# A change to a kernel

A Trainium2 kernel in Tile. Each change is traced through the code before it is run; then its result is given, and at the end why.

## The inputs

From the reference program:

~~~python
D_MODEL = 1024
BATCH = 1
SEQ = 1024
DEPTH = 2
GRID_W = 64
CTX_LEN = 256
MIX_WIDTH = D_MODEL
N_MIXERS = 4
GROUP_WIDTH = MIX_WIDTH // N_MIXERS
HEAD_DIM = 64
RWKV_HEADS = GROUP_WIDTH // HEAD_DIM
DECAY_LORA = 64
ICLR_LORA = 64
GATE_LORA = 128
READ_COLS = GATE_LORA + GROUP_WIDTH
STATE_COLS = 2 * GROUP_WIDTH + 2 * DECAY_LORA + 2 * ICLR_LORA
RWKV_COLS = READ_COLS + STATE_COLS
POOL_WINDOWS = (2, 4, 8, 16)
POOL_GROUP_DIM = GROUP_WIDTH // len(POOL_WINDOWS)
FOURIER_GROUPS = 4
FOURIER_GROUP_DIM = GROUP_WIDTH // FOURIER_GROUPS
CONV_WIDTH = 31
N_IN = RWKV_COLS + GROUP_WIDTH + GROUP_WIDTH + 2 * GROUP_WIDTH
D_FF = -(-8 * D_MODEL // (3 * 256)) * 256
RMS_EPS = 1e-6
GN_EPS = 64e-5
LN_EPS = 1e-5
POS_BASE = 10000.0
kernel_name = 'hybrid_rwkv7_pool_fnet_conformer_dit'
~~~

The reference program's inputs, by name, type and shape:

~~~text
x: float32 [1, 1024, 1024]
c: float32 [1, 1024]
ctx: float32 [1, 256, 1024]
c_ctx: float32 [1024]
w_mod: float32 [2, 1024, 6144]
b_mod: float32 [2, 6144]
norm1_g: float32 [2, 1024]
norm2_g: float32 [2, 1024]
w_in: float32 [2, 1024, 2176]
w_out: float32 [2, 1024, 1024]
rwkv_mu_prev: float32 [2, 1152]
rwkv_mu_next: float32 [2, 1152]
rwkv_w0: float32 [2, 2, 256]
rwkv_w2: float32 [2, 2, 64, 256]
rwkv_a0: float32 [2, 2, 256]
rwkv_a2: float32 [2, 2, 64, 256]
rwkv_g2: float32 [2, 128, 256]
rwkv_k_k: float32 [2, 256]
rwkv_k_a: float32 [2, 256]
rwkv_r_k: float32 [2, 4, 64]
rwkv_gn_w: float32 [2, 256]
rwkv_gn_b: float32 [2, 256]
pool_w: float32 [2, 4, 64, 64]
pool_scale: float32 [2, 256]
fourier_w: float32 [2, 256, 256]
conv_dw_w: float32 [2, 31, 256]
conv_dw_b: float32 [2, 256]
conv_ln_g: float32 [2, 256]
conv_ln_b: float32 [2, 256]
conv_pw: float32 [2, 256, 256]
ffn_w_in: float32 [2, 1024, 5632]
ffn_w_out: float32 [2, 2816, 1024]
final_norm_g: float32 [1024]
~~~

## The kernel

This version passes the check below. Parts that the changes do not touch are left out, as marked.

~~~python
import math
from contextlib import contextmanager
import numpy as np
import concourse.bass as bass
from concourse import mybir
F32 = mybir.dt.float32
F32R = mybir.dt.float32r
AF = mybir.ActivationFunctionType
ALU = mybir.AluOpType
PSUM = bass.MemoryType.PSUM
DRAM = bass.MemoryType.DRAM
L = 2
D = 1024
T = 1024
TC = 256
NK = 8
NIN = 17
G = 256
NFF = 22
GRID_W = 64
TBS = [("x", 0, 512), ("x", 512, 512), ("c", 0, 256)]
EC = math.exp(-0.5)
PASS = 1e-3 / 2.4
GAPS = 14
MLAG = 3
CLAG = (4, 1, 2)
TAPS = 8
PREPG = 8
WRING = 3
F2 = 8
M2 = 4
T2 = 73
SPRI = 1000
OLAG = 4
SIDEP = 2
MODP = 2
MODPE = ((3, 0), (5, 0))
MK = 7
FR = "c2"
FILL = ((2.6, 1.2, 0.9), (2.3, 1.0, 0.9))
LA = 2
NC = 14
ORD = (1, 0)
OFILL = (1.0, 0.3, 0.8, 1.0)
LOP = (0, 2, 4)
SPV = ("11", "T1", "T2")
FF2 = ((0, 4), (4, 8), (8, 12), (12, 16), (16, 18), (18, 22))
POOL_W = (2, 4, 8, 16)
CB_GL, CB_R, CB_K, CB_V, CB_W, CB_A, CB_POOL, CB_FOUR, CB_CA, CB_CB = 0, 1, 3, 5, 7, 8, 9, 11, 13, 15
PV = [("n1g", 8), ("n2g", 8), ("bmod", 48), ("mup", 9), ("mun", 9), ("w0", 4), ("a0", 4), ("kk", 2), ("ka", 2),
      ("rk", 2), ("gnw", 2), ("gnb", 2), ("psc", 2), ("dwb", 2), ("lng", 2), ("lnb", 2), ("dww", 62)]
PV_OFF, _o = {}, 0
for _n, _w in PV:
    PV_OFF[_n] = _o
    _o += _w
PV_N = _o
CV = [("ident", 128), ("ones", 128), ("blk", 128), ("hs", 512), ("mask", 128), ("c64", 128), ("s64", 128), ("pinv", 2),
      ("pedge", 32), ("eps", 4), ("altcol", 2), ("tinit", 256)]
CV_OFF, _o = {}, 0
for _n, _w in CV:
    CV_OFF[_n] = _o
    _o += _w
CV_N = _o
def tile_hybrid_dit(tc, I, out, dbg=None, nlayers=L):
    nc = tc.nc
    from contextlib import ExitStack
    es = ExitStack()
    with es:
        cpool = es.enter_context(tc.tile_pool(name="cpool", bufs=1))
        big = es.enter_context(tc.tile_pool(name="big", bufs=1))
        pps = es.enter_context(tc.tile_pool(name="pps", bufs=1, space=PSUM))
        dr = es.enter_context(tc.tile_pool(name="dr", bufs=1, space=DRAM))
        K = _Kernel(tc, nc, cpool, big, pps, dr, I, out, dbg)
        K.run(nlayers)
class _Kernel:
    NB = {"t2": T2, "f2": F2, "c2": 10, "cp": 2, "m2": M2, "ps": 2, "pb": 2, "pc": 2, "pf": 2}
    NG = 2
    def __init__(s, tc, nc, cpool, big, pps, dr, I, out, dbg):
        s.tc, s.nc, s.cpool, s.big, s.pps, s.dr, s.I, s.out, s.dbg = tc, nc, cpool, big, pps, dr, I, out, dbg
        s.n = s.ngp = s.ndense = 0
        s.lo_eng = nc.vector
    def nm(s, base):
        s.n += 1
        return f"{base}{s.n}"
    def t2(s, dt=F32, tag="t2"):
        return s.big.tile([128, 512], dt, tag=tag, name=s.nm(tag + "_"), bufs=s.NB[tag])
    def f2(s, dt=F32):
        return s.t2(dt, "f2")
    def g(s):
        return s.big.tile([128, 128], F32, tag="g", name=s.nm("g_"), bufs=s.NG)
    def gg(s):
        return s.big.tile([128, 256], F32, tag="gg", name=s.nm("gg_"), bufs=2)
    def ps(s, tag="ps"):
        return s.pps.tile([128, 512], F32, tag=tag, name=s.nm(tag + "_"), bufs=s.NB[tag])
    def gps(s):
        s.ngp += 1
        return s.ps(("ps", "pc", "pb")[s.ngp % 3])
    def rows(s, nrow, segs, tag="t2"):
        res = [[None, None, None] for _ in range(nrow)]
        for r in res:
            if "x" in segs:
                r[0], r[1] = s.t2(tag=tag), s.t2(tag=tag)
        if "c" in segs:
            for a in range(0, nrow, 2):
                t = s.t2(tag=tag)
                for b in range(min(2, nrow - a)):
                    res[a + b][2] = t[:, b * 256:(b + 1) * 256]
        return res
    def act_row(s, segs):
        r = [None, None, None]
        for i, (seg, o, n) in enumerate(TBS):
            if seg not in segs:
                continue
            if seg == "x":
                r[i] = (s.t2(F32R), s.t2(F32R))
            else:
                t = s.t2(F32R)
                r[i] = (t[:, 0:256], t[:, 256:512])
        return r
    def mm(s, o, l, r, start, stop):
        s.nc.tensor.matmul(o, l, r, start=start, stop=stop)
    @contextmanager
    def ahead(s, by):
        s.tc.cur_priority -= by
        yield
        s.tc.cur_priority += by
    def dump(s, name, ap, off=0):
        if s.dbg and name in s.dbg:
            w = ap.shape[-1]
            s.nc.sync.dma_start(s.dbg[name][:, off:off + w], ap)
    def lab(s, x):
        s.label = x
        if s.dbg is not None:
            s.dbg.setdefault("_labs", []).append((s.nc.cur_bb.bb.instructions[-1].name, x))
    def consts(s):
        nc = s.nc
        s.fg = s.cpool.tile([128, 8], F32, name="fg")
        s.cc = s.cpool.tile([128, 8, 2], F32, name="cc")
        nc.sync.dma_start(s.cc, s.I["cc"])
        s.sc = s.cpool.tile([128, 8, 2], F32, name="sc")
        nc.scalar.activation(s.sc, s.cc, AF.Silu)
        s.pv = [s.cpool.tile([128, PV_N], F32, name=f"pv{l}") for l in range(L)]
        cv = s.cpool.tile([128, CV_N], F32, name="cv")
# ... lines 144 to 148 left out
        s.mod = [s.cpool.tile([128, 2, 48], F32, name=f"mod{l}") for l in range(L)]
        s.dv = []
        for l in range(L):
            d = s.cpool.tile([128, 85], F32, name=f"dv{l}")
            t = s.cpool.tile([128, 9], F32, name=f"dvt{l}")
# ... lines 154 to 161 left out
        s.A = [s.cpool.tile([128, 2, 2, 8], F32, name=f"A{l}") for l in range(L)]
    def P(s, l, n, j=None):
        o = PV_OFF[n]
        w = dict(PV)[n]
        return s.pv[l][:, o:o + w] if j is None else s.pv[l][:, o + j:o + j + 1]
    def mod_tile(s, l, j, half, k, tag):
        w = s.t2(tag=tag if l or j > 1 or k < MK else "m2")
        s.nc.sync.dma_start(w, s.I["wmod"][l, 2 * j + half, k // 2][:, (k % 2) * 512:(k % 2 + 1) * 512])
        return w
    def mod_done(s, l, j, half, pt, nt):
        nc = s.nc
        o = j * 8 + half * 4
        nc.vector.tensor_tensor(
            s.mod[l][:, 0:nt, o:o + 4],
            pt[:, 0:4 * nt].rearrange("p (b t) -> p t b", t=nt),
            s.P(l, "bmod")[:, o:o + 4].unsqueeze(1).broadcast_to([128, nt, 4]), ALU.add)
        if j in (1, 4):
            ni = 0 if j == 1 else 1
            g = s.P(l, "n1g" if ni == 0 else "n2g")
            for t in range(nt):
                nc.vector.scalar_tensor_tensor(s.A[l][:, t, ni, half * 4:half * 4 + 4], s.mod[l][:, t, o:o + 4], 1.0,
                                               g[:, half * 4:half * 4 + 4], ALU.add, ALU.mult)
    def mod_pe(s, l, j, half, tag="m2"):
        nc = s.nc
        s.lab("mod")
        ps = s.ps("pf")
        for k in range(8):
            s.mm(ps[0:2, :], s.sc[:, k, :], s.mod_tile(l, j, half, k, tag), k == 0, k == 7)
            yield 2048 * PASS
        row = s.t2(tag=tag)
        nc.scalar.copy(row[0:2, :], ps[0:2, :])
        yield 1
        pt = s.ps("pf")
        for b in range(4):
            s.mm(pt[:, 2 * b:2 * b + 2], row[0:2, b * 128:(b + 1) * 128], s.C["ident"][0:2, 0:2], True, True)
        s.mod_done(l, j, half, pt, 2)
        yield 2048 * PASS
    def mod_sum(s, l, j, half, dve, lag=0, tag="t2", atag=None):
        nc = s.nc
        nt = 1 if l == L - 1 and j > 1 else 2
        acc = [s.t2(tag=atag or tag) for _ in range(nt)]
        for k in range(8):
            s.lab("mod")
            w = s.mod_tile(l, j, half, k, tag)
            for t in range(nt):
                sc = s.sc[:, k, t:t + 1]
                if dve and k:
                    nc.vector.scalar_tensor_tensor(acc[t], w, sc, acc[t], ALU.mult, ALU.add)
                elif dve:
                    nc.vector.tensor_scalar(acc[t], w, sc, None, ALU.mult)
                elif k:
                    x = s.t2(tag=tag)
                    nc.scalar.activation(x, w, AF.Copy, scale=sc)
                    nc.gpsimd.tensor_tensor(acc[t], acc[t], x, ALU.add)
                else:
                    nc.scalar.activation(acc[t], w, AF.Copy, scale=sc)
            yield
        for _ in range(lag):
            yield 1
        s.lab("mod")
        pt = s.ps("pf")
        for b in range(4):
            for t in range(nt):
                s.mm(pt[:, nt * b + t:nt * b + t + 1], acc[t][:, b * 128:(b + 1) * 128], s.C["ones"][:, 0:1], True, True)
        s.mod_done(l, j, half, pt, nt)
    def mod_step(s):
        s.nmod += 1
        if s.nmod % MODP == 0:
            for m in list(s.mods):
                x = next(m, 0)
                if x == 0:
                    s.mods.remove(m)
                elif x is None:
                    break
    def wsplit(s, raw, tag="f2", eng=None):
        hi, lo = [s.t2(F32R, tag)[:, :raw.shape[-1]] for _ in range(2)]
        s.split(raw, hi, lo, eng)
        return hi, lo
    def wload(s, src, lo=0, hi=1024, tag="f2", eng=None, rtag="m2"):
        r = []
        for o in range(lo, hi, 512):
            w = min(512, hi - o)
            raw = s.t2(tag=rtag)[:, :w]
            s.nc.sync.dma_start(raw, src[:, o:o + w])
            hl = s.wsplit(raw, tag, eng)
            r += [tuple(x[:, i * 128:(i + 1) * 128] for x in hl) for i in range(w // 128)]
        return r
    def wload2(s, src, cb, f0):
        raw = s.t2(tag="m2")
        s.nc.sync.dma_start(raw.rearrange("p (c n) -> p c n", c=2),
                            src[cb:cb + 2, :, f0 * 128:f0 * 128 + 256].rearrange("c p n -> p c n"))
        hl = s.wsplit(raw)
        return [[tuple(x[:, (2 * c + i) * 128:(2 * c + i + 1) * 128] for x in hl) for i in range(2)] for c in range(2)]
    def gemm(s, ps, w, acts, n):
        last = len(acts) - 1
        for i, ((wh, wl), (ah, al)) in enumerate(zip(w, acts)):
            s.mm(ps[:, :n], wh, ah, i == 0, False)
            s.mm(ps[:, :n], wh, al, False, False)
            s.mm(ps[:, :n], wl, ah, False, i == last)
    def split(s, src, hi, lo, eng=None):
        s.nc.scalar.copy(hi, src)
        (eng or s.lo_eng).tensor_tensor(lo, src, hi.bitcast(F32), ALU.subtract)
    def rstd_g(s, parts, n, nch, epscol, heads, ptag, tiles):
# ... lines 265 to 284 left out
        r = tiles(len(parts))
        nc.scalar.activation(r[:, :w], ps[:, :w], AF.Sqrt, bias=s.C["eps"][:, epscol:epscol + 1], scale=1.0 / nch)
        nc.vector.reciprocal(r[:, :w], r[:, :w])
        yield
        yield
        ps = s.ps(ptag)
# ... lines 291 to 293 left out
    def rstd(s, *a):
        g = s.rstd_g(*a)
        while True:
            try:
                next(g)
            except StopIteration as e:
                return e.value
    def norm_r(s, h, tb, tag="ps", sq="t2"):
        return s.rstd([h[k][tb] for k in range(NK)], TBS[tb][2], D, 0, False, tag, lambda j: s.t2(tag=sq))
    def norm_tb(s, l, ni, h, tb, act, r=None):
        if r is None:
            r = s.norm_r(h, tb)
        for _ in s.norm_g(l, ni, h, tb, act, r):
            pass
    def norm_g(s, l, ni, h, tb, act, r):
        nc = s.nc
        t = 0 if TBS[tb][0] == "x" else 1
        shj = 0 if ni == 0 else 3
        for k in range(NK):
            hi, lo = act[k][tb]
            sh = s.mod[l][:, t, shj * 8 + k:shj * 8 + k + 1]
            xn = s.t2(tag="c2")[:, :lo.shape[-1]]
            nc.vector.scalar_tensor_tensor(xn, h[k][tb], s.A[l][:, t, ni, k:k + 1], r, ALU.mult, ALU.mult)
            nc.scalar.activation(hi, xn, AF.Identity, bias=sh)
            nc.vector.scalar_tensor_tensor(lo, xn, sh, hi.bitcast(F32), ALU.add, ALU.subtract)
            yield k
    def shift(s, l, cb, u, o):
        nc = s.nc
        mp, mn, c0 = s.P(l, "mup", cb), s.P(l, "mun", cb), s.dv[l][:, cb:cb + 1]
        for tb, (seg, _, n) in enumerate(TBS):
            if u[tb] is None:
                continue
            nc.scalar.activation(o[tb], u[tb], AF.Identity, scale=c0)
            nc.vector.scalar_tensor_tensor(o[tb][:, 1:n], u[tb][:, 0:n - 1], mp, o[tb][:, 1:n], ALU.mult, ALU.add)
            nc.vector.scalar_tensor_tensor(o[tb][:, 0:n - 1], u[tb][:, 1:n], mn, o[tb][:, 0:n - 1], ALU.mult, ALU.add)
        if u[0] is not None:
            nc.vector.scalar_tensor_tensor(o[1][:, 0:1], u[0][:, 511:512], mp, o[1][:, 0:1], ALU.mult, ALU.add)
            nc.vector.scalar_tensor_tensor(o[0][:, 511:512], u[1][:, 0:1], mn, o[0][:, 511:512], ALU.mult, ALU.add)
    def dense(s, l, cb, acts, segs, tag="pf"):
        w = s.wload(s.I["win"][l, cb])
        s.u = u = s.rows(1, segs)[0]
        for tb in range(3):
            if u[tb] is not None:
                yield from s.dense_tb(w, u, acts, tb, tag)
    def dense_tb(s, w, u, acts, tb, tag):
        n = TBS[tb][2]
        ps = s.ps(tag)
# ... lines 341 to 347 left out
                if i == NK - 1:
                    s.nc.scalar.copy(u[tb], ps[:, :n])
                yield n * 6 * PASS
    def first(s, l):
        F = _Rwkv()
        F.w = [s.wload(s.I["win"][l, cb], tag="t2" if l else "f2", rtag="m2" if l else FR) for cb in (CB_W, CB_A)]
        F.u = [s.rows(1, ("x", "c"))[0] for _ in range(2)]
        return F
    def first_tb(s, F, acts, tb):
        s.lab("first")
        for b in range(2):
            for _ in s.dense_tb(F.w[b], F.u[b], acts, tb, "pf"):
                pass
    def spill(s, rows, dst):
        for tb, (_, o, n) in enumerate(TBS):
            if rows[tb] is not None:
                s.nc.sync.dma_start(dst[:, 512 * tb:512 * tb + n], rows[tb])
    def conv1(s, l, R, acts, segs, tag):
        nc = s.nc
        R.hc = []
        for b in range(2):
            s.lab("conv1")
            yield from s.dense(l, CB_CA + b, acts, segs, tag)
            ua = s.u
            yield from s.dense(l, CB_CB + b, acts, segs, tag)
            for tb in range(3):
                if ua[tb] is not None:
                    nc.scalar.activation(s.u[tb], s.u[tb], AF.Tanh, scale=0.5)
                    nc.vector.scalar_tensor_tensor(ua[tb], s.u[tb], 1.0, ua[tb], ALU.add, ALU.mult)
            d = s.dr.tile([128, 1280], F32, name=s.nm("hc"))
            s.spill(ua, d)
            R.hc.append(d)
        R.conv1 = True
    def rest(s, l, R, acts, segs):
        nc = s.nc
        R.pu, R.eo = [], {}
        for b in range(2):
            s.lab("v")
            yield from s.dense(l, CB_V + b, acts, ("x", "c"))
            s.spill(s.shifted(l, CB_V + b, s.u, ("x", "c")), R.rows["v"][:, b, :])
        for b in range(2):
            s.lab("pool1")
            yield from s.dense(l, CB_POOL + b, acts, segs)
            d = s.dr.tile([128, 1280], F32, name=s.nm("pu"))
            s.spill(s.u, d)
            R.pu.append(d)
        R.pool1 = True
        for b in range(2):
            s.lab("four1")
            yield from s.dense(l, CB_FOUR + b, acts, segs)
            s.four1(R, b, s.u, segs)
        s.lab("gate")
        yield from s.dense(l, CB_GL, acts, R.segs_r)
        o = s.shifted(l, CB_GL, s.u, R.segs_r)
        for a in o:
            if a is not None:
                nc.scalar.activation(a, a, AF.Tanh, scale=0.5)
                nc.gpsimd.tensor_scalar(a, a, 0.5, 0.5, ALU.mult, ALU.add)
        s.spill(o, R.gl)
    BLOCKS = [("x", 0, 352), ("x", 352, 352), ("x", 704, 320), ("c", 0, 256)]
    def window(s, src, seg, o, m, halo, tag):
        n, base = (1024, 0) if seg == "x" else (256, 1024)
        w = s.t2(tag=tag)
        lo, hi = max(o - halo, 0), min(o + m + halo, n)
        a, b = lo - o + halo, hi - o + halo
        if a:
            s.nc.gpsimd.memset(w[:, 0:a], 0.0)
        if b < m + 2 * halo:
            s.nc.gpsimd.memset(w[:, b:m + 2 * halo], 0.0)
        s.nc.sync.dma_start(w[:, a:b], src[:, base + lo:base + hi])
        return w
    def conv2(s, l, R, segs, swB, ymix):
        nc = s.nc
        while not R.conv1:
            yield
        for seg, o, m in s.BLOCKS:
            if seg not in segs:
                continue
            a2 = []
            for b in range(2):
                s.lab("conv2")
                w = s.window(R.hc[b], seg, o, m, 15, "c2")
                a, g = s.t2(tag="c2")[:, :m], s.t2(tag="c2")[:, :m]
                tap = lambda j: s.dv[l][:, 23 + b * 31 + j:24 + b * 31 + j]
                nc.vector.tensor_scalar(a, w[:, 15:15 + m], tap(15), s.P(l, "dwb", b), ALU.mult, ALU.add)
                nc.scalar.activation(g, w[:, 14:14 + m], AF.Copy, scale=tap(14))
                yield
                rest = [j for j in range(31) if j not in (14, 15)]
                for q, j in enumerate(rest):
                    if q % 5 in (1, 3):
                        t_ = s.t2(tag="cp")[:, :m]
                        nc.scalar.activation(t_, w[:, j:j + m], AF.Copy, scale=tap(j))
                        nc.gpsimd.tensor_tensor(g, g, t_, ALU.add)
                    else:
                        nc.vector.scalar_tensor_tensor(a, w[:, j:j + m], tap(j), a, ALU.mult, ALU.add)
                    if q % TAPS == TAPS - 1:
                        yield
                nc.vector.tensor_tensor(a, a, g, ALU.add)
                a2.append(a)
            s.weave.start(s.conv3(l, seg, o, m, a2, swB, ymix), tail=True)
    def conv3(s, l, seg, o, m, a2, swB, ymix):
        nc = s.nc
        for _ in range(CLAG[0]):
            yield
        s.lab("conv3")
        ps = s.ps()
# ... lines 454 to 458 left out
        for _ in range(CLAG[1]):
            yield
        tl = [sq, s.t2(tag="c2")[:, :m], s.t2(tag="c2")[:, :m]]
        r = yield from s.rstd_g(a2, m, G, 1, False, "ps", lambda j: tl[j])
        for b in range(2):
            nc.vector.tensor_tensor(a2[b], a2[b], r, ALU.mult)
            nc.scalar.activation(a2[b], a2[b], AF.Silu, bias=s.P(l, "lnb", b), scale=s.P(l, "lng", b))
        for _ in range(CLAG[2]):
            yield
# ... lines 468 to 474 left out
    def ystore(s, k, o, y, ymix):
        s.nc.sync.dma_start(ymix[k][:, o:o + y.shape[-1]], y)
        s.dump(f"y{k}", y, o)
    def pool(s, l, R, segs, swA, ymix):
        nc = s.nc
        while not R.pool1:
            yield
        for b in range(2):
            for seg, o, m_ in s.BLOCKS:
                if seg not in segs:
                    continue
                s.lab("pool")
                n = 1024 if seg == "x" else 256
                W = m_ + 16
# ... lines 489 to 508 left out
                for e, t in ((0, 0), (1, n - 8)):
                    if not o <= t < o + m_:
                        continue
                    t -= o
# ... lines 513 to 518 left out
                s.mm(ps[:, :m_], swA[1][:, 256 + b * 128:256 + (b + 1) * 128], d[:, :m_], True, True)
                nc.scalar.activation(tot[:, :m_], ps[:, :m_], AF.Identity, scale=s.P(l, "psc", b))
                s.ystore(2 + b, (0 if seg == "x" else 1024) + o, tot[:, :m_], ymix)
    def four1(s, R, b, u, segs):
        nc = s.nc
        for seg in segs:
            H = 512 if seg == "x" else 128
            a0, a1 = (u[0], u[1]) if seg == "x" else (u[2][:, 0:128], u[2][:, 128:256])
            ev, od = s.t2()[:, :H], s.t2()[:, :H]
            nc.scalar.copy(ev[:, 0:1], a0[:, 0:1])
            nc.scalar.copy(od[:, 0:1], a1[:, 0:1])
            nc.vector.tensor_tensor(ev[:, 1:H], a0[:, 1:H], a1[:, H - 1:0:-1], ALU.add)
            nc.vector.tensor_tensor(od[:, 1:H], a0[:, 1:H], a1[:, H - 1:0:-1], ALU.subtract)
            R.eo[seg, b] = e = s.dr.tile([128, 2 * H], F32, name=s.nm("eo"))
            nc.sync.dma_start(e[:, 0:H], ev)
            nc.sync.dma_start(e[:, H:2 * H], od)
    def four2(s, R, segs, swB, ymix):
# ... lines 536 to 540 left out
            ps = s.ps("pf")
# ... lines 542 to 545 left out
        for seg in segs:
            s.lab("four2")
            n = 1024 if seg == "x" else 256
            H = n // 2
# ... lines 550 to 556 left out
            ps = s.ps("pf")
# ... lines 558 to 565 left out
            for ti in range(nt):
                ps = s.ps("pf")
# ... lines 568 to 574 left out
                yield 1.7
            altr = s.t2(tag="m2")
            nc.sync.dma_start(altr[0:1, 0:H], s.I["alt" + seg])
            ac = 0 if seg == "x" else 1
            altcol = s.C["altcol"][:, ac:ac + 1]
            ps = s.ps("pf")
# ... lines 581 to 588 left out
            for part in range(2):
                pb = [s.ps("pf"), s.ps("pf")]
                for ti in range(nt):
                    tab = s.t2(tag="m2")
                    nc.sync.dma_start(tab[:, :H], s.I["dft" + seg][ti][:, part * H:(part + 1) * H])
                    for b in range(2):
# ... lines 595 to 597 left out
                for b in range(2):
# ... lines 599 to 616 left out
                    else:
                        s.ystore(4 + b, 1024, yt[:, 0:256], ymix)
    def shifted(s, l, cb, u, segs):
        o = s.rows(1, segs)[0]
        s.shift(l, cb, u, o)
        return o
    def rwkv1(s, l, R, first, acts, segs, segs_r, swA, ymix, start):
        nc = s.nc
        both = ("x", "c")
        R.l, R.segs_r, R.swA, R.ymix = l, segs_r, swA, ymix
        R.store, R.rings = {}, {}
        R.rows = {n: s.dr.tile([128, 2, 1280], F32, name=s.nm("rw")) for n in ("wa", "k", "kn", "r", "v")}
        R.gl = s.dr.tile([128, 1280], F32, name=s.nm("rw"))
        def weave(g):
            for _ in g:
                for a in list(late):
                    if next(a, 0) == 0:
                        late.remove(a)
                s.mod_step()
                if s.nmod % SIDEP == 0:
                    s.weave.step()
        def pr(cb, segs):
            weave(s.dense(l, cb, acts, segs, "pc"))
            return s.shifted(l, cb, s.u, segs)
        def knorm(b, k):
            for tb, (seg, _, n) in enumerate(TBS):
                s.lab("knorm")
                sq, r = s.t2(), s.t2()
                nc.scalar.activation(sq[:, :n], k[tb], AF.Square, scale=s.P(l, "kk", b))
                w = n // 4
                yield
                yield
                ps = s.ps("pb")
                for g in range(4):
                    s.mm(ps[32 * g:32 * g + 32, :w], s.C["blk"][:, 48:80], sq[:, g * w:(g + 1) * w], True, True)
                nc.scalar.activation(r[:, :w], ps[:, :w], AF.Sqrt)
                nc.vector.tensor_scalar(r[:, :w], r[:, :w], 1e-12, None, ALU.max)
                nc.vector.reciprocal(r[:, :w], r[:, :w])
                yield
                yield
                yield
                ps = s.ps("pb")
                for g in range(4):
                    s.mm(ps[:, g * w:(g + 1) * w], s.C["hs"][:, g * 128:(g + 1) * 128], r[:, :w], True, True)
                nc.vector.scalar_tensor_tensor(sq[:, :n], k[tb], s.dv[l][:, 11 + b:12 + b], ps[:, :n], ALU.mult, ALU.mult)
                nc.sync.dma_start(R.rows["kn"][:, b, 512 * tb:512 * tb + n], sq[:, :n])
        late = []
        s.mods, s.nmod = [] if l else [s.mod_pe(l, j, half, "t2") if (j, half) in MODPE else s.mod_sum(l, j, half, half, 4)
                                       for j in range(2, 6) for half in range(2)], 0
        for b, u in enumerate(first.u):
            o = s.shifted(l, (CB_W, CB_A)[b], u, both)
            if b == 0:
                for a in o:
                    nc.scalar.activation(a, a, AF.Tanh)
            s.spill(o, R.rows["wa"][:, b, :])
        start()
        weave(s.conv1(l, R, acts, segs, "pc"))
        for b in range(2):
            s.lab("rwkvproj")
            k = pr(CB_K + b, both)
            s.spill(k, R.rows["k"][:, b, :])
            late.append(knorm(b, k))
        for b in range(2):
            s.spill(pr(CB_R + b, segs_r), R.rows["r"][:, b, :])
        assert not late
        R.smask = s.t2()
        nc.gpsimd.memset(R.smask, 1.0)
        nc.gpsimd.memset(R.smask.rearrange("p (c t) -> p c t", t=64)[:, :, 0:1], 0.0)
    def rwkv2(s, R, fill):
        hss = [("c", i) for i in range(2)] + [("x", i) for i in range(8)]
        N = len(hss)
        F = [s.stage(R, *h) for h in hss]
        W = s.weave
        W.filler = fill
        tx = {}
        for it in range(-3, N):
            while it == -1 and not R.rest2:
                W.fill(1.0)
            if it == -1:
                s.lo_eng = s.nc.gpsimd
            ch = iter(())
            if it >= 0:
                if it + 1 < N:
                    s.states(R, F[it + 1])
                ch = s.chain(R, F[it], F[it + 1] if it + 1 < N else None)
            for g in range(GAPS):
                if g == 0:
                    if 0 <= it + 1 < N:
                        if it == -1:
# ... lines 706 to 723 left out
                W.step()
                W.fill(FILL[R.l][min(max(it + 2, 0), 2)])
            for _ in ch:
                pass
# ... lines 728 to 730 left out
        if F[-1].rd:
            W.start(s.finish(R, F[-1]))
        while W.live:
            W.step()
            W.fill(FILL[R.l][2])
    def rg(s, R, name, depth, tag="t2"):
        ring = R.rings.setdefault(name, [[], 0])
        if len(ring[0]) < depth:
            ring[0].append(s.t2(tag=tag))
        ring[1] += 1
        return ring[0][(ring[1] - 1) % depth]
    def stage(s, R, seg, i):
        F = _Rwkv()
        F.seg, F.i, F.ne = seg, i, (2 if seg == "c" else 8)
        F.e = [i, F.ne - 1 - i]
        F.off = 1024 if seg == "c" else 0
        F.rd = seg in R.segs_r
        return F
    def slices(s, R, name, F, ring):
        v = s.rg(R, ring, 1).rearrange("q (b d t) -> q b d t", b=2, d=2)
        for d in range(2):
            o = F.off + 128 * F.e[d]
            s.nc.sync.dma_start(v[:, :, d, :], R.rows[name][:, :, o:o + 128])
        return v
    def loads(s, R, F):
        F.wa, F.k, F.kn = [s.slices(R, n, F, n) for n in ("wa", "k", "kn")]
        if F.rd:
            F.r = s.slices(R, "r", F, "r")
    @staticmethod
    def nat(v, b, d, rev=True):
        return v[:, b, d, ::-1] if d and rev else v[:, b, d, :]
    def prep(s, R, F):
# ... lines 763 to 775 left out
        for d in range(2):
            ps = psd[d]
            for j, (dst, bias) in enumerate(((sg, 13), (av, 17))):
                for p in range(2):
                    o, b = (2 * j + p) * 128, bias + 2 * d + p
                    nc.scalar.activation(dp(dst)[:, d, p, :], ps[:, o:o + 128], AF.Tanh, scale=0.5, bias=s.dv[l][:, b:b + 1])
            if d == 0:
                yield
# ... lines 784 to 789 left out
        nc.vector.tensor_tensor_scan(iP, R.smask, sg, 0.0, ALU.mult, ALU.add)
        nc.scalar.activation(Pt, iP, AF.Exp, scale=-0.5 * EC)
        nc.scalar.activation(iP, iP, AF.Exp, scale=0.5 * EC)
        F.PC = s.big.tile([128, 8], F32, tag="pcs", name=s.nm("pcs"), bufs=5)
        nc.gpsimd.tensor_scalar(F.PC, Pt.rearrange("q (u t) -> q u t", t=64)[:, :, 63], 1.0, 0.0, ALU.mult, ALU.add)
        for p in range(2):
            nc.scalar.activation(dp(kd)[:, :, p, :], dp(av)[:, :, p, :], AF.Identity, scale=s.dv[l][:, 21 + p:22 + p], bias=s.dv[l][:, 9 + p:10 + p])
        yield
        F.KR = [s.rg(R, f"KR{d}", 4) for d in range(2)]
# ... lines 799 to 819 left out
        if rd:
# ... lines 821 to 823 left out
            R.store["k", F.seg, F.i] = s.dr.tile([128, 512], F32, name=s.nm("ks"))
# ... lines 825 to 830 left out
    def inner(s, R, F):
        nc = s.nc
        BK = F.BK
        N = 128 if F.rd else 64
        F.W = [[s.rg(R, f"W{h}{d}", WRING) for d in range(2)] for h in range(2)]
        Ad = s.dr.tile([2, 2, 4, 2, 32, 32], F32, name=s.nm("Ad"))
        for d in range(2):
# ... lines 838 to 843 left out
            for h in range(2):
                ps = psh[h]
                W = F.W[h][d].rearrange("q (u n) -> q u n", n=128)
# ... lines 847 to 870 left out
        U = s.g()
        def at(t, o, *dims):
            return bass.AP(t.tensor, t.offset + o, [t.ap[0], *dims])
        for a in range(2):
            e, x = (nc.vector, nc.gpsimd)[a], As[a][:, :]
            D = lambda o, *dims: at(x, 16 * a + o, [132, 4], *dims)
# ... lines 877 to 884 left out
        T_ = Tt[:, :]
# ... lines 886 to 903 left out
        Td = s.dr.tile([2, 8, 2, 32, 32], F32, name=s.nm("Td"))
# ... lines 905 to 912 left out
    def states(s, R, F):
        F.VS, F.UV = [[s.rg(R, f"{n}{h}", 2) for h in range(2)] for n in ("VS", "UV")]
# ... lines 915 to 921 left out
        ps = s.ps("pb")
# ... lines 923 to 937 left out
        for _ in range(MLAG):
# ... lines 939 to 951 left out
        ps = s.ps("pb")
# ... lines 953 to 968 left out
        ps = s.ps("pb")
# ... lines 970 to 976 left out
    def chain(s, R, F, nxt):
        nc = s.nc
        own = [slice(0, 64), slice(64, 128)]
        DPH = [(d, p, h) for d in range(2) for p in range(2) for h in range(2)]
# ... lines 981 to 986 left out
        for c in range(2):
# ... lines 988 to 995 left out
            G_ = s.gg()
# ... lines 997 to 1033 left out
    def finish(s, R, F):
        nc = s.nc
        l = R.l
        lab = lambda: s.lab(f"rread.{F.seg}{F.i}")
        lab()
        key = F.seg, F.ne - 1 - F.i
        if F.i < F.ne // 2:
            R.store["y", F.seg, F.i] = s.dr.tile([128, 512], F32, name=s.nm("yb"))
# ... lines 1042 to 1048 left out
        r_, v_ = s.slices(R, "r", F, "rr"), s.slices(R, "v", F, "vv")
        gl = s.rg(R, "gg", 1)[:, 0:256].rearrange("q (d t) -> q d t", d=2)
        for d in range(2):
            o = F.off + 128 * F.e[d]
            nc.sync.dma_start(gl[:, d, :], R.gl[:, o:o + 128])
        yield
        yield
# ... lines 1056 to 1062 left out
        ps = s.ps("pb")
# ... lines 1064 to 1069 left out
        lab()
        ps = yield from s.rstd_g([y], 512, 64, 2, True, "pb", lambda j: w[j])
        lab()
        nc.vector.tensor_tensor(y, y, ps, ALU.mult)
        for p in range(2):
            nc.scalar.activation(dp(y)[:, :, p, :], dp(y)[:, :, p, :], AF.Identity, scale=s.P(l, "gnw", p), bias=s.P(l, "gnb", p))
        ps = s.ps("pb")
        s.mm(ps, s.C["blk"], ks, True, True)
# ... lines 1078 to 1083 left out
        ps = s.ps("pb")
        for d in range(2):
            for p in range(2):
                s.mm(dp(ps)[:, d, p, :], R.swA[0][:, p * 128:(p + 1) * 128], gl[:, d, :], True, True)
        yield
        lab()
# ... lines 1090 to 1097 left out
    def run(s, nlayers):
# ... lines 1099 to 1103 left out
        def load(tb, k):
            seg, o, n = TBS[tb]
            nc.sync.dma_start(h[k][tb], s.I["xT"][:, k, 512 * tb:512 * tb + n])
            if seg == "c":
                return
            hv = h[k][tb].rearrange("p (r c) -> p r c", c=GRID_W)
            if k < 4:
                r0 = k * 16 + o // 64
                pe = pos[:, r0:r0 + 8].unsqueeze(2).broadcast_to([128, 8, 64])
            else:
                pe = pos[:, k * 64 - 192:k * 64 - 128].unsqueeze(1).broadcast_to([128, 8, 64])
            nc.vector.tensor_tensor(hv, hv, pe, ALU.add)
        mods = [s.mod_pe(0, 1, 0, "t2"), s.mod_sum(0, 1, 1, True, tag="t2"), s.mod_pe(0, 0, 0, "t2"), s.mod_sum(0, 0, 1, False, tag="t2")]
        for k in range(NK):
            for g in mods:
                next(g)
        for k in range(NK):
# ... lines 1121 to 1123 left out
        first = s.first(0)
        for g in mods:
            for _ in g:
                pass
        s.lab("norm1")
        for tb in (1, 2):
            for k in range(NK):
                load(tb, k)
        acts = [s.act_row(("x", "c")) for _ in range(NK)]
        for tb in range(3):
            s.lab("norm1")
            s.norm_tb(0, 0, h, tb, acts, r[tb])
            if not tb:
                r += [s.norm_r(h, tb, "pc", "c2") for tb in (1, 2)]
            s.first_tb(first, acts, tb)
        for l in range(nlayers):
            last = l == L - 1
            segs = ("x",) if last else ("x", "c")
            tbs = [tb for tb in range(3) if TBS[tb][0] in segs]
            swA, swB = [s.t2(), s.t2()], [s.t2(), s.t2()]
            ymix = [s.dr.tile([128, 1280], F32, name=s.nm("ymix")) for k in range(NK)]
            ho = [s.dr.tile([128, 1280], F32, name=s.nm("ho")) for k in range(NK)]
            hd = [s.dr.tile([128, 1280], F32, name=s.nm("hd")) for _ in range(NK)]
            def start(h=h):
                for i in range(2):
                    nc.sync.dma_start(swA[i], s.I["swA"][l][:, i * 512:(i + 1) * 512])
                    nc.sync.dma_start(swB[i], s.I["swB"][l][:, i * 512:(i + 1) * 512])
                for tb in tbs:
                    for k in range(NK):
                        n = TBS[tb][2]
                        nc.sync.dma_start(hd[k][:, 512 * tb:512 * tb + n], h[k][tb])
            hid = [s.dr.tile([128, 1280], F32, name=s.nm("hid")) for _ in range(NFF)]
            h2, acts2 = [[None] * 3 for _ in range(NK)], [[None] * 3 for _ in range(NK)]
            s.lab("rwkvproj")
            R = _Rwkv()
            R.conv1 = R.pool1 = R.rest2 = R.sided = R.ctx = False
            def fill():
                for x in s.rest(l, R, acts, segs):
                    s.mod_step()
                    yield x
                assert not s.mods
                R.rest2 = True
                yield from s.four2(R, segs, swB, ymix)
                while not R.sided or not (last or R.ctx):
                    yield None
                for tb in tbs[::-1]:
                    yield from s.outp(l, tb, hd, ho, ymix)
                if not last:
                    yield from norm2c()
                    for f in range(NC):
                        yield from s.ffn1_ctx(l, f, [a[2] for a in acts2], hid[f])
            def norm2c():
                for _ in range(2):
                    yield
                s.lab("norm2")
                hc = s.rows(NK, ("c",))
                for k in range(NK):
                    h2[k][2] = hc[k][2]
                    nc.sync.dma_start(hc[k][2], ho[k][:, 1024:1280])
                yield
                r = yield from s.rstd_g([h2[k][2] for k in range(NK)], 256, D, 0, False, "ps", lambda j: s.t2())
                for k in range(NK):
                    acts2[k][2] = s.act_row(("c",))[2]
                for _ in s.norm_g(l, 1, h2, 2, acts2, r):
                    if _ % 2:
                        yield
            def side():
                yield from s.conv2(l, R, segs, swB, ymix)
                yield from s.pool(l, R, segs, swA, ymix)
                while len(s.weave.tails):
                    yield
                R.sided = True
            s.weave = _Weave(s, None)
            s.weave.start(side())
            s.rwkv1(l, R, first, acts, ("x", "c") if not last else ("x",), segs, swA, ymix, start)
            s.rwkv2(R, fill())
            h, acts = h2, acts2
            ws = []
            s.lab("outproj")
            ya = [None] * 2
            for tb in range(2):
                ya[tb] = []
                for k in range(2):
                    y = s.t2()
                    nc.sync.dma_start(y, ymix[k][:, 512 * tb:512 * tb + 512])
                    ya[tb].append((s.t2(F32R), s.t2(F32R)))
                    s.split(y, *ya[tb][k])
                    s.weave.fill(OFILL[0])
                if not ws:
                    for cb in range(0, NK, 2):
                        ws += s.wload2(s.I["wout"][l], cb, 0)
                        s.weave.fill(OFILL[0])
            wg = s.ffn1_weights(l, not last)
            B = {n: [None] * 4 for n in ("11", "21", "22", "T1", "T2", "T3", "T4")}
            pr = s.ffn1_acts(l, h, B)
            for tb in range(2):
                s.lab("outproj")
                for cb in range(NK):
                    h[cb][tb] = s.t2()
                    nc.sync.dma_start(h[cb][tb], ho[cb][:, 512 * tb:512 * tb + 512])
                    s.resid(l, 2, cb, tb, ws[cb], ya[tb], h)
                    nc.sync.dma_start(ho[cb][:, 512 * tb:512 * tb + 512], h[cb][tb])
                    s.weave.fill(OFILL[1])
                    s.lab("outproj")
                if not tb:
                    for _ in range(ORD[l]):
                        next(pr)
            s.mods = [] if last else [s.mod_sum(l + 1, j, half, True, 0, "m2", "cp") for j in range(6) for half in range(2)]
            s.nmod = 0
            s.ffn1(l, wg, pr, B, [a[2] for a in acts], hid)
            for k in range(NK):
                for tb in tbs:
                    n = TBS[tb][2]
                    if n == 512:
                        h[k][tb] = s.t2()
                    elif k % 2 == 0:
                        t = s.t2()
                        h[k][tb], h[k + 1][tb] = t[:, 0:256], t[:, 256:512]
                    nc.sync.dma_start(h[k][tb], ho[k][:, 512 * tb:512 * tb + n])
            for f0, f1 in FF2:
                s.lab("ffn2")
                hr = [s.act_row(segs) for f in range(f0, f1)]
                for f in range(f0, f1):
                    for tb in tbs:
                        n = TBS[tb][2]
                        x = s.t2(tag="c2")[:, :n]
                        nc.sync.dma_start(x, hid[f][:, 512 * tb:512 * tb + n])
                        s.split(x, *hr[f - f0][tb], nc.gpsimd)
                ws = []
                for cb in range(NK):
                    w = s.t2(tag="m2")[:, :(f1 - f0) * 128]
                    nc.sync.dma_start(w, s.I["ffout"][l][cb, :, f0 * 128:f1 * 128])
                    hl = s.wsplit(w, "f2" if f1 < NFF or cb < 4 else "t2")
                    w = [tuple(x[:, i * 128:(i + 1) * 128] for x in hl) for i in range(f1 - f0)]
                    if f1 < NFF:
                        s.mod_next()
                        s.lab("ffn2")
                        for tb in tbs:
                            s.resid(l, 5, cb, tb, w, [a[tb] for a in hr], h)
                    else:
                        ws.append(w)
            while s.mods:
                s.mod_next()
            order = [2, 0, 1] if not last else tbs
            for tb in order:
                s.lab("ffn2")
                for cb in range(NK):
                    s.resid(l, 5, cb, tb, ws[cb], [a[tb] for a in hr], h)
                if not last:
                    if tb == order[0]:
                        first = s.first(l + 1)
# ... lines 1275 to 1283 left out
    def ffn1_acts(s, l, h, B):
        nc = s.nc
        X = [[None] * 2 for _ in range(NK)]
        def sp(n, k, x):
            B[n][k] = hl = s.t2(F32R), s.t2(F32R)
            nc.scalar.copy(hl[0], x)
            (nc.vector if n in SPV else nc.gpsimd).tensor_tensor(hl[1], x, hl[0].bitcast(F32), ALU.subtract)
        r = []
        for tb in range(2):
            while len(r) < 2:
                s.lab("norm2")
                r.append(s.norm_r(h, len(r), "ps", "t2"))
                yield
            s.lab("norm2")
            for k in range(NK):
# ... lines 1299 to 1306 left out
                s.lab("norm2")
            if not tb:
                yield
        for k in range(4):
            for n, o, a, b in (("T1", X[k][0], X[k][1], X[k][0]), ("T3", X[k][1], X[k + 4][1], X[k][1]),
# ... lines 1312 to 1315 left out
                s.lab("norm2")
        while s.weave.filler is not None:
            s.weave.fill(1e9)
        yield
    def ffn1_weights(s, l, ctx):
        nc = s.nc
        def load(f):
            r = []
            for o, q in ((0, 0), (NFF, 0), (NFF, 1), (0, 1)):
                t = s.t2(tag="c2")
                nc.sync.dma_start(t, s.I["ffin"][l, o + f][:, q * 512:(q + 1) * 512])
                r.append(t)
            return r
        def sp(x):
            hi, lo = s.t2(F32R, "f2"), s.t2(F32R, "f2")
            nc.scalar.copy(hi, x)
            s.nw += 1
            (nc.gpsimd if s.nw % 7 in LOP else nc.vector).tensor_tensor(lo, x, hi.bitcast(F32), ALU.subtract)
            return hi, lo
# ... lines 1335 to 1354 left out
    def ffn1(s, l, wg, acts, B, bc, hid):
        nc = s.nc
        q = []
        def take():
            while len(q) <= LA:
                w = next(wg, None)
                if w is None:
                    break
                q.append(w)
            return q.pop(0)
        def prod(w, b):
            ps = s.gps()
            part(ps, w, b, True, True)
            return ps
        def part(ps, w, b, start, stop):
            wh, wl = w
            for k in range(4):
                c = slice(k * 128, (k + 1) * 128)
                s.mm(ps, wh[:, c], b[k][0], start and k == 0, False)
                s.mm(ps, wh[:, c], b[k][1], False, False)
                s.mm(ps, wl[:, c], b[k][0], False, stop and k == 3)
        tt = nc.vector.tensor_tensor
        for f in range(NFF):
            s.lab("ffn")
            ctx = bc[0] is not None and f >= NC
            w = take()
            while B["T4"][3] is None:
                next(acts)
            P1 = prod(w, B["11"])
# ... lines 1384 to 1386 left out
                cx = s.ps("pf")
                part(cx[:, 0:256], w, bc[0:4], True, False)
            w5, w6, w = take(), take(), take()
            sg = s.t2()
            P5 = prod(w5, B["T1"])
            P6 = prod(w6, B["T2"])
            u2, v = s.t2(), s.t2()
            tt(u2, P6, p1, ALU.add)
            tt(v, P5, u2, ALU.add)
            P2 = prod(w, B["21"])
            tt(sg, P2, p1, ALU.add)
            nc.scalar.activation(sg, sg, AF.Silu)
            s.mod_next()
            s.lab("ffn")
            if ctx:
                part(cx[:, 0:256], w, bc[4:8], False, True)
                w = take()
                part(cx[:, 256:512], w, bc[0:4], True, False)
                sc = s.t2()
                nc.scalar.activation(sc[:, 0:256], cx[:, 0:256], AF.Silu)
            P7 = prod(take(), B["T3"])
            tt(u2, P7, u2, ALU.add)
            c22 = s.t2()
            tt(c22, P7, v, ALU.add)
            P3 = prod(take(), B["22"])
            tt(v, P3, v, ALU.add)
            nc.scalar.activation(v, v, AF.Silu)
            tt(v, c22, v, ALU.mult)
            nc.sync.dma_start(hid[f][:, 512:1024], v)
            s.mod_next()
            s.lab("ffn")
            w = take()
            P4 = prod(w, B["T4"])
            tt(u2, P4, u2, ALU.add)
            tt(u2, u2, sg, ALU.mult)
            nc.sync.dma_start(hid[f][:, 0:512], u2)
            if ctx:
                part(cx[:, 256:512], w, bc[4:8], False, True)
                tt(sc[:, 0:256], cx[:, 256:512], sc[:, 0:256], ALU.mult)
                nc.sync.dma_start(hid[f][:, 1024:1280], sc[:, 0:256])
            s.mod_next()
    def ffn1_ctx(s, l, f, bc, hid):
        nc = s.nc
        s.lab("ffnc")
        cx = s.ps("pf")
        for i in range(2):
            w = s.wload(s.I["ffin"][l, i * NFF + f], tag="c2", eng=nc.gpsimd)
            for k in range(NK):
                wh, wl = w[k]
                ah, al = bc[k]
                c = cx[:, i * 256:(i + 1) * 256]
                s.mm(c, wh, ah, k == 0, False)
                s.mm(c, wh, al, False, False)
                s.mm(c, wl, ah, False, k == NK - 1)
                if k % 2:
                    yield 256 * 6 * PASS
        sc = s.t2(tag="cp")[:, 0:256]
        nc.scalar.activation(sc, cx[:, 0:256], AF.Silu)
        nc.vector.tensor_tensor(sc, cx[:, 256:512], sc, ALU.mult)
        nc.sync.dma_start(hid[:, 1024:1280], sc)
    def mod_next(s):
        while s.mods:
            if next(s.mods[0], 0) == 0:
                s.mods.pop(0)
            else:
                break
    def outp(s, l, tb, hi_, ho, ymix):
        nc = s.nc
        seg, _, n = TBS[tb]
        t, ks = (0, range(2, NK)) if seg == "x" else (1, range(NK))
        s.lab("outp")
        acts = []
        for k in ks:
            y = s.t2()[:, :n]
            nc.sync.dma_start(y, ymix[k][:, 512 * tb:512 * tb + n])
            if seg == "c":
                a = s.t2(F32R, "c2")
                a = a[:, 0:256], a[:, 256:512]
            else:
                a = s.t2(F32R, "c2"), s.t2(F32R, "c2" if k < 6 else "cp")
            s.split(y, *a)
            acts.append(a)
            yield 0.1
        for _ in range(OLAG):
            yield None
        for cb in range(NK):
# ... lines 1473 to 1476 left out
            ps = s.ps("pf")
            for i, ((wh, wl), (ah, al)) in enumerate(zip(w, acts)):
# ... lines 1479 to 1481 left out
                if i == len(acts) - 1:
                    gate = s.mod[l][:, t, 16 + cb:17 + cb]
                    nc.vector.scalar_tensor_tensor(r, ps[:, :n], gate, r, ALU.mult, ALU.add)
                    nc.sync.dma_start(ho[cb][:, 512 * tb:512 * tb + n], r)
                if i % 2:
                    yield n * 6 * PASS
    def final(s, h, tb):
        nc = s.nc
        r = s.norm_r(h, tb)
        for k in range(NK):
            y = s.t2()
            nc.vector.scalar_tensor_tensor(y, h[k][tb], s.fg[:, k:k + 1], r, ALU.mult, ALU.mult)
            nc.sync.dma_start(s.out[:, k, 512 * tb:512 * tb + 512], y)
    def resid(s, l, gj, cb, tb, w, acts, h):
        seg, _, n = TBS[tb]
        t = 0 if seg == "x" else 1
        ps = s.gps()
        s.gemm(ps, w, acts, n)
        s.nc.vector.scalar_tensor_tensor(h[cb][tb], ps[:, :n], s.mod[l][:, t, gj * 8 + cb:gj * 8 + cb + 1],
                                         h[cb][tb], ALU.mult, ALU.add)
class _Rwkv:
    pass
class _Weave:
    def __init__(s, k, fill):
        s.k, s.live, s.labs, s.tails, s.filler, s.owed = k, [], {}, [], fill, 0.0
    def next(s, g, end):
        s.k.lab(s.labs.get(g, s.k.label))
        r = next(g, end)
        s.labs[g] = s.k.label
        if r is end and g in s.tails:
            s.tails.remove(g)
        return r
    def start(s, g, tail=False):
        s.live.append(g)
        if tail:
            s.tails.append(g)
        return g
    def step(s):
        for g in list(s.live):
            if s.next(g, s) is s:
                s.live.remove(g)
    def drain(s, g):
        while g in s.live:
            if s.next(g, s) is s:
                s.live.remove(g)
    def fill(s, cost):
        s.owed += cost
        while s.filler is not None and s.owed > 0:
            c = s.next(s.filler, s)
            if c is s:
                s.filler = None
            elif c is None:
                s.owed = 0.0
                break
            else:
                s.owed -= c
def _chan(a):
    a = np.asarray(a)
    c = a.shape[-1]
    return np.moveaxis(a.reshape(a.shape[:-1] + (c // 128, 128)), -1, 0)
def _const_arrays():
    cv = np.zeros((128, CV_N), np.float32)
    def put(n, a):
        cv[:, CV_OFF[n]:CV_OFF[n] + a.shape[1]] = a
# ... lines 1546 to 1568 left out
    def enc(p):
        a = np.arange(p, dtype=np.float32)[:, None] * om[None, :].astype(np.float32)
        return np.concatenate([np.sin(a), np.cos(a)], axis=-1).astype(np.float32)
# ... lines 1572 to 1593 left out
    for seg, n in (("x", T), ("c", TC)):
        H = n // 2
# ... lines 1596 to 1609 left out
def _pack(i):
    i = {k: np.asarray(v) for k, v in i.items()}
    A = _const_arrays()
# ... lines 1613 to 1615 left out
    def wt(w):
        l, k, c = w.shape
        return w.reshape(l, k // 128, 128, c // 128, 128).transpose(0, 3, 2, 1, 4).reshape(l, c // 128, 128, k)
# ... lines 1619 to 1624 left out
    G_ = lambda n: np.moveaxis(_chan(i[n]), 1, 0)
# ... lines 1626 to 1643 left out
def kernel(**inputs):
    import concourse.bacc as _bacc
    import concourse.tile as _tile
    from concourse.bass_utils import run_bass_kernel_spmd as _run
    nc = _bacc.Bacc("TRN2", target_bir_lowering=False, num_devices=1)
    arrays, I = {}, {}
    for name, a in _pack(inputs).items():
        arrays[f"in_{name}"] = a
        I[name] = nc.dram_tensor(f"in_{name}", a.shape, mybir.dt.from_np(a.dtype), kind="ExternalInput").ap()
    out = nc.dram_tensor("out_0", (128, NK, T), F32, kind="ExternalOutput").ap()
# ... lines 1654 to 1659 left out
~~~

## The check

Each version is built for the chip and then run in the instruction-level simulator with its race detector on. The run must end, and the outputs must be finite and agree with the reference within bounds. A version can fail by a data race, a semaphore race, a deadlock, NaN or inf, wrong values, a read of memory that it has not written, or a refusal by the build. The simulator fills memory that was never written with NaN and refuses most reads of bytes that still belong to an earlier tile. Tile gives a tile its slot at its first write; tiles of one tag take their slots in the order in which the code first writes them, while other ready work may be reordered; a deadlock over slots is found when the kernel is built.

## Change 1, to the kernel above

~~~diff
--- before.py
+++ after.py
@@ -34,10 +34,10 @@
 OLAG = 4
 SIDEP = 2
 MODP = 2
-MODPE = ((3, 0), (5, 0))
+MODPE = ((3, 0),)
 MK = 7
 FR = "c2"
-FILL = ((2.6, 1.2, 0.9), (2.3, 1.0, 0.9))
+FILL = ((2.0, 1.5, 1.5), (2.0, 1.2, 1.1))
 LA = 2
 NC = 14
 ORD = (1, 0)
@@ -385,6 +385,15 @@
             s.lab("v")
             yield from s.dense(l, CB_V + b, acts, ("x", "c"))
             s.spill(s.shifted(l, CB_V + b, s.u, ("x", "c")), R.rows["v"][:, b, :])
+        s.lab("gate")
+        yield from s.dense(l, CB_GL, acts, R.segs_r)
+        o = s.shifted(l, CB_GL, s.u, R.segs_r)
+        for a in o:
+            if a is not None:
+                nc.scalar.activation(a, a, AF.Tanh, scale=0.5)
+                nc.gpsimd.tensor_scalar(a, a, 0.5, 0.5, ALU.mult, ALU.add)
+        s.spill(o, R.gl)
+        R.rest2 = True
         for b in range(2):
             s.lab("pool1")
             yield from s.dense(l, CB_POOL + b, acts, segs)
@@ -396,14 +405,6 @@
             s.lab("four1")
             yield from s.dense(l, CB_FOUR + b, acts, segs)
             s.four1(R, b, s.u, segs)
-        s.lab("gate")
-        yield from s.dense(l, CB_GL, acts, R.segs_r)
-        o = s.shifted(l, CB_GL, s.u, R.segs_r)
-        for a in o:
-            if a is not None:
-                nc.scalar.activation(a, a, AF.Tanh, scale=0.5)
-                nc.gpsimd.tensor_scalar(a, a, 0.5, 0.5, ALU.mult, ALU.add)
-        s.spill(o, R.gl)
     BLOCKS = [("x", 0, 352), ("x", 352, 352), ("x", 704, 320), ("c", 0, 256)]
     def window(s, src, seg, o, m, halo, tag):
         n, base = (1024, 0) if seg == "x" else (256, 1024)
@@ -662,7 +663,7 @@
                 nc.sync.dma_start(R.rows["kn"][:, b, 512 * tb:512 * tb + n], sq[:, :n])
         late = []
         s.mods, s.nmod = [] if l else [s.mod_pe(l, j, half, "t2") if (j, half) in MODPE else s.mod_sum(l, j, half, half, 4)
-                                       for j in range(2, 6) for half in range(2)], 0
+                                       for j in range(2, 5) for half in range(2)], 0
         for b, u in enumerate(first.u):
             o = s.shifted(l, (CB_W, CB_A)[b], u, both)
             if b == 0:
@@ -1161,8 +1162,9 @@
                 for x in s.rest(l, R, acts, segs):
                     s.mod_step()
                     yield x
-                assert not s.mods
-                R.rest2 = True
+                while s.mods:
+                    s.mod_step()
+                    yield None
                 yield from s.four2(R, segs, swB, ymix)
                 while not R.sided or not (last or R.ctx):
                     yield None
@@ -1228,7 +1230,7 @@
                 if not tb:
                     for _ in range(ORD[l]):
                         next(pr)
-            s.mods = [] if last else [s.mod_sum(l + 1, j, half, True, 0, "m2", "cp") for j in range(6) for half in range(2)]
+            s.mods = [] if last else [s.mod_sum(i, j, half, True, 0, "m2", "cp") for i, j0 in ((l, 5), (l + 1, 0)) for j in range(j0, 6) for half in range(2)]
             s.nmod = 0
             s.ffn1(l, wg, pr, B, [a[2] for a in acts], hid)
             for k in range(NK):
@@ -1424,7 +1426,8 @@
                 part(cx[:, 256:512], w, bc[4:8], False, True)
                 tt(sc[:, 0:256], cx[:, 256:512], sc[:, 0:256], ALU.mult)
                 nc.sync.dma_start(hid[f][:, 1024:1280], sc[:, 0:256])
-            s.mod_next()
+            for _ in range(2):
+                s.mod_next()
     def ffn1_ctx(s, l, f, bc, hid):
         nc = s.nc
         s.lab("ffnc")
~~~

### Trace

1. Hunks, in the diff's order.
- `MODPE` loses (5,0). `FILL` becomes (2.0, 1.5, 1.5) and (2.0, 1.2, 1.1).
- `rest`: the gate block moves ahead of pool1 and four1, and `R.rest2 = True` now follows it. It touches t2, m2 and f2 tiles, PSUM tag pf and DRAM `R.gl`.
- `s.mods` in `rwkv1` covers j = 2..4, so six generators instead of eight.
- `fill()`: the assert becomes a loop over `mod_step` with `yield None`; the old place of `rest2` is gone.
- `run`: the late mods list gains (l,5) in both halves, with tags m2 and cp.
- `ffn1`: the last `mod_next` of each f runs twice.

2. MODPE and the j range. Is anything of `s.mod[0]` read before it is written? Columns 40..47 (j = 5) are read by `resid(l, 5, ...)` in ffn2 only. `outp` reads 16+cb, the outproj `resid` reads j = 2, and `norm_g` with ni = 1 reads j = 3 and the A of j = 4. The j = 5 pair heads the late list. One `mod_next` consumes one yield, and a generator has 8 yields with lag 0. At the 17th call both halves are done. `ffn1` makes 3+1 calls per f, so 88 in 22 trips, all before the first ffn2 `resid`. The columns are written in time.

3. Does the longer late list finish? It has 14 generators, hence 112 yields. `ffn1` gives 88 and the five early FF2 groups give 8 each, 128 together. `while s.mods` stands behind that. For l = 0 the comprehension evaluates `i` as 0 and then 1, and `mod_sum(0,5,..)` has nt = 2, the same two cp accumulators and m2 weights as its neighbours. In `mod_tile`, j > 1 selects the given tag, m2. For layer 1 the list is empty and `mod[1]` j = 5 was made in layer 0. The operands keep their kinds. This hunk holds.

4. The loop in `fill()`. Can `while s.mods` spin? `yield None` makes `_Weave.fill` zero `owed` and return, and every call advances `nmod`, with every second one stepping the generators. It ends. `mod_step` closes over the same `s.mods`, and `outp` and `norm2c` come after it. With `s.mods = []` in layer 1 it passes straight through.

5. Data behind the early flag. `rwkv2` holds at `while it == -1 and not R.rest2: W.fill(1.0)`. Later readers need `R.rows["v"]` and `R.gl`. Both spills now precede the flag in the code. `R.pu` and `R.eo` are read by `pool`, which tests `R.pool1`, and by `four2`, which runs after `rest`. Reads therefore follow writes in program order. `lo_eng` switches to gpsimd while four denses remain; `split` subtracts SBUF from SBUF there, which touches no PSUM, so GpSimd may do it.

6. What else did the flag hold back? It also held back ring growth while `acts` was live. `dense` of pool1 and four1 reads every `acts[k][tb]`. `act_row(("x","c"))` takes 2+2+1 = 5 t2 tiles, and eight rows make 40. They are released only after the matmuls of the last four1 dense. The t2 tag has `T2 = 73` slots. How far does `rwkv2` run before that?

7. Remaining cost after the flag, in `FILL` units. A 512-column yield costs 512*6*PASS = 1.28, covering six passes, i.e. two k. By that cost a 512 block is about 5.12 and a 256 block about 2.56, so a dense over x and c is about 12.8. The `i` test in `dense_tb` is left out; six passes per charge is read from the cost and from the same `if i % 2` pattern in `outp`. Pool1 and four1 are four denses, about 51.
At it = -1 and it = 0 the index is 1 and 2, both 1.5 in layer 0, and GAPS = 14, so each iteration pays 21. After both, 42 is paid. At the first line of it = 1 about 9 remains, most of the last four1 dense, so all 40 acts tiles are still held.

8. Long-lived t2 tiles at it = 1, where `s.states(R, F[2])` is called.
- acts 40; swA and swB 4 (still needed by pool, finish and four2); `R.smask` 1.
- rings wa, k, kn, r with depth 1: 4.
- `VS0, VS1, UV0, UV1`, depth 2, for F[0] and F[1]: 8.
- `KR0, KR1`, depth 4, if only F[0], F[1], F[2] are prepared: 6.
- `W{h}{d}`, four per stage: 8 for F[0] and F[1], 12 once F[2] has been through `inner`.
The sum is 71 with 8 W tiles, or 75 with 12. The schedule of prep and inner is in the left-out part of `rwkv2`, so it is not certain which applies.

9. Does 71 fit with what `rest` still needs? The last dense needs `s.u` of 3 t2 tiles (`rows(1, segs)`), giving 74, and `four1` adds `ev` and `od`. The mod generators may add accumulators and weights in t2. Further rings of prep and chain are left out and can only add. `finish` for F[1], when started, asks for rr, vv, gg and scratch. All exceed 73.

10. Can a ring slot free itself? `rg` stores the tile in `R.rings` and reuses it for later stages up to F[9], so its last accessor is far later in the code. The acts slots wait for matmuls traced later. Those matmuls write pf PSUM with two buffers, drained by `s.nc.scalar.copy(u[tb], ps[:, :n])` into t2 tiles whose first write stands behind the ring tile in tag order. So the u tile waits for a slot, pf fills, the last acts reads never issue, and no slot returns. That is a circular wait over slots, found when the kernel is built.

11. The earlier code for comparison: at the flag, `rest` was complete, so the 40 acts slots were free before VS, UV and the later W and KR tiles were written. Moving the flag removes exactly that release.

12. Weighing. The mod hunks, the extra `mod_next` and the DRAM order hold. The t2 demand from step 8 on exceeds 73 while acts is live, subject to the unseen stage schedule. The forecast is a slot deadlock at build.

Verdict before the run: it deadlocks (chance of passing: 24 in 100).

### Result

The version deadlocked.

~~~text
DeadlockException: Deadlock detected!
Tile ps_770_3663 (needed by I-3665, InstMatmult from kernel.py::121) is waiting for a slot of tag 'ps' of pool 'pps' (bufs=2); all of that tag's slots are held by ps_766_3631, ps_767_3632.
Tile t2_760_3623 (needed by I-3624, InstTensorCopy from kernel.py::921) is waiting for a slot of tag 't2' of pool 'big' (bufs=73); all of that tag's slots are held by t2_109_437, t2_110_438, t2_111_439, t2_112_440, t2_113_441, t2_114_442, t2_115_443, t2_116_444, t2_117_445, t2_118_446, t2_119_447, t2_120_448, t2_121_449, t2_122_450, t2_123_451, t2_124_452, t2_125_453, t2_126_454, t2_127_455, t2_128_456, t2_129_457, t2_130_458, t2_131_459, t2_132_460, t2_133_461, t2_134_462, t2_135_463, t2_136_464, t2_137_465, t2_138_466, t2_139_467, t2_140_468, t2_141_469, t2_142_470, t2_143_471, t2_144_472, t [cut]
Tile pf_787_3773 (needed by I-3774, InstMatmult from kernel.py::121) is waiting for a slot of tag 'pf' of pool 'pps' (bufs=2); all of that tag's slots are held by pf_768_3647, pf_775_3721.
Tile m2_945_4848 (needed by I-4849, InstDMACopy from kernel.py::594) is waiting for a slot of tag 'm2' of pool 'big' (bufs=4); all of that tag's slots are held by m2_926_4725, m2_933_4766, m2_941_4818, m2_944_4844.
Tile c2_887_4446 (needed by I-4448, InstTensorTensor from kernel.py::501) is waiting for a slot of tag 'c2' of pool 'big' (bufs=10); all of that tag's slots are held by c2_791_3811, c2_792_3812, c2_802_3932, c2_803_3933, c2_846_4155, c2_847_4156, c2_861_4283, c2_862_4284, c2_872_4394, c2_886_4445.
If the tiles on a line above must be live at the same time, raise bufs= for their tag or give some of them another tag.
  line 1657, in kernel: with _tile.TileContext(nc, schedule_with_timeline_sim=True) as tc:
~~~

## Trying a fix

Steps 6 to 10 found this fault. `t2_760_3623` is the t2 tile refused beyond `bufs=73`, its holder list cut; `ps_770_3663` and `pf_787_3773` are starved PSUM waits. The repair to try is to withhold `R.rest2` until four1 and remaining mods release their t2 tiles; the old place does both.

~~~diff
--- before.py
+++ after.py
@@ -394,5 +394,4 @@
                 nc.gpsimd.tensor_scalar(a, a, 0.5, 0.5, ALU.mult, ALU.add)
         s.spill(o, R.gl)
-        R.rest2 = True
         for b in range(2):
             s.lab("pool1")
@@ -1166,4 +1165,5 @@
                     s.mod_step()
                     yield None
+                R.rest2 = True
                 yield from s.four2(R, segs, swB, ymix)
                 while not R.sided or not (last or R.ctx):
~~~

The hold at `it == -1` again lasts until every reader of the 40 `acts` tiles is written, so later VS, UV, KR and W tiles can take their slots. The hold loop still ends, since each fill advances `mod_step`. The new risk is the larger `FILL`: about 21 per iteration may bring `norm2c`, with some 12 long-lived t2 tiles, inside the recurrence. With 40 slots returned that likely fits, though left-out rings leave doubt. Chance of passing: 77 in 100.

The patched version passed the check.

The run confirms that holding the flag until `rest` and the mods are through removes the deadlock; the patched version was not run on a chip. The patch cures the fault for the check. It gives up the overlap of the recurrence with pool1 and four1, but keeps the gate order, `FILL` and the mod hunks. "Steps 6 to 10 found this fault" takes in step 7's wrong count. The forecast guessed at left-out rings.

## Why change 1 failed

The rule comes from the message and the text of the check: a tile needs a free slot at its first write, and tiles of one tag are first written in code order. Before the change, `rwkv2` held at `while it == -1 and not R.rest2:` until `rest` was complete, so every read of the `acts` rows stood in the code before the t2 ring tiles of `states` that `R.rings` keeps.

On a chip. The build stops while the instructions are being ordered, so no program exists and nothing reaches a chip.

The trace in hindsight. The trace's forecast was right. Steps 6 and 11 decided it: the moved flag lets the rings grow while `acts` is live. Step 5 holds for the data. Step 7 is false where it says that about 9 remains and that all 40 acts tiles are still held. It leaves out the fills of it = -3 and it = -2, which pay 28 times 2.0, or 56, before the line that tests the flag. By its own cost the two v denses and the gate take 38.4, so the flag is set during it = -2 and 17.6 of the 51.2 is paid by the end of that iteration. With 42 more, 98 is paid at the first line of it = 1 against 89.6 for all seven denses. By the printed fills the last reads of `acts` are then already in the code, and step 8's sums at that line would be 31 and 35. The shortage therefore likely belongs to an earlier iteration. For the same reason step 5's "while four denses remain" is false: about 33.6, fewer than three denses, remains when `lo_eng` is switched. Step 3's "112 yields" and 128 calls recount correctly, as does step 2's 88; step 8's 71 and 75 add up correctly, but only with the 40 of step 7. Step 9's sums, 74 and above, rest on the same 40, so its "All exceed 73" does not hold at that line. Steps 8 to 10 rested on left-out lines of `rwkv2`, `prep` and `inner` and on the inferred cost in `dense_tb`; the chain in step 10 is likely, since the message names t2, ps and pf but not the circle. The result settles that t2 ran out. The refused `t2_760_3623` is needed at line 921, which lies in `front_b`, and its printed holders carry consecutive names, `t2_109_437` to `t2_144_472`, as the `acts` rows would. Which stage had been prepared stays open. The patched version passed with the changed `FILL` and the gate block still ahead of pool1, so with the flag at its later place neither blocks the build.

To carry over. When a flag that lets a second phase start is moved earlier in a generator, add up the slots of each shared tag that the unfinished part still holds, plus those that the second phase keeps for its whole run.
